# A change to a kernel

A Trainium2 kernel in raw Bass. Each change is traced through the code before it is run; then its result is given, and at the end why.

## The inputs

From the reference program:

~~~python
D_MODEL = 1024
BATCH = 1
SEQ = 256
DEPTH = 1
N_MEM = 256
HEAD_DIM = 64
FOX_HEADS = D_MODEL // HEAD_DIM
FOX_W = FOX_HEADS * HEAD_DIM
SB_HEADS = D_MODEL // HEAD_DIM
SB_W = SB_HEADS * HEAD_DIM
LRU_W = D_MODEL
LRU_BLOCKS = D_MODEL // HEAD_DIM
LRU_BW = LRU_W // LRU_BLOCKS
LRU_CONV = 4
LRU_C = 8.0
MEM_HEADS = 4
MEM_HD = D_MODEL // MEM_HEADS
MEM_W = MEM_HEADS * MEM_HD
N_BRANCH = 4
BRANCH_W = D_MODEL
D_FF = ((8 * D_MODEL // 3 + 255) // 256) * 256
FFN_CONV = 3
Q_BLOCK = 128
EPS = 1e-6
N_IN = 3 * FOX_W + FOX_HEADS + 2 * LRU_W + 3 * SB_W + MEM_W + N_BRANCH * D_MODEL
DEPTH_2 = 2
GRID_W = 64
CTX_LEN = 256
BRANCH_W_2 = 512
NA_HEADS = 8
NA_DH = BRANCH_W_2 // NA_HEADS
NA_WIN_R = 8
NA_WIN_C = 16
DA_HEADS = 4
DA_DH = 64
DA_VD = 2 * DA_DH
DA_QK = DA_HEADS * 2 * DA_DH
GM_GROUPS = 4
GM_CHUNK = 128
GM_GW = BRANCH_W_2 // GM_GROUPS
N_BRANCH_2 = 3
N_EXPERTS = 16
EC_CAPACITY = 2
EXPERT_FF = 1024
ROPE_THETA = 10000.0
ROPE_AXIS = DA_DH // 2
N_MOD = 6
def setup_inputs(seed=0):
    out = dict(first_inputs(seed))
    for name, value in second_inputs(seed + 1).items():
        if name != "x":
            out[name + "_2"] = value
    return out
def setup_inputs(seed=0):
    import zlib
    import numpy as np
    out = dict(_drawn_inputs(seed))
    spreads = {}
    factors = {'attn_norm_g': 5.416,
     'mem_norm_g': 8.0,
     'fox_q_norm_g': 8.0,
     'fox_k_norm_g': 8.0,
     'lru_conv_b': 4.619,
     'lru_b_a': 21.411,
     'lru_b_x': 8.0,
     'mem_q_norm_g': 8.0,
     'mem_k_norm_g': 8.0,
     'b_gate': 8.0,
     'ffn_norm_g': 4.198,
     'ffn_conv_b': 8.0,
     'g_norm1_2': 3.32,
     'g_norm2_2': 4.277,
     'na_rpb_2': 25.742,
     'da_lam_q1_2': 7.172,
     'da_lam_k1_2': 8.0,
     'da_lam_q2_2': 5.335,
     'da_lam_k2_2': 43.196,
     'da_subln_g_2': 25.078,
     'gm_ln_g_2': 5.86,
     'gm_ln_b_2': 8.0,
     'gm_b_s_2': 3.535}
    for name, (base, spread) in spreads.items():
        noise = np.random.default_rng([zlib.crc32(name.encode()), seed]).standard_normal(out[name].shape)
        drawn = base * np.exp(spread * noise) if base else spread * noise
        out[name] = jnp.asarray(drawn.astype(out[name].dtype))
    for name, factor in factors.items():
        out[name] = (out[name] * factor).astype(out[name].dtype)
    return out
~~~

## The kernel

This version passes the check below. Parts that the changes do not touch are left out, as marked.

~~~python
import math
from contextlib import ExitStack
import numpy as np
import concourse.bass as bass
from concourse import mybir
F32 = mybir.dt.float32
F32R = mybir.dt.float32r
ACT = mybir.ActivationFunctionType
ALU = mybir.AluOpType
AX = mybir.AxisListType
P = 128
D = 1024
DC = D // P
T = 256
TT = T // P
HD = 64
# ... lines 17 to 19 left out
LAYERS = 2
# ... lines 21 to 27 left out
EPS = 1e-6
# ... lines 29 to 35 left out
NB = 8
# ... lines 37 to 88 left out
    at = 22 * 4
# ... lines 90 to 100 left out
    for layer in range(LAYERS):
# ... lines 102 to 110 left out
def _block_places(layer):
    oldest = EXPERTS_AT[layer] // 2 % R
    pairs = [f"ring{((oldest + 1) // 2 + j) % 3}" for j in range(3)]
    if layer == 0:
        once, turn = ["hi", "far", *pairs, "near"], ["hi", "far", *pairs]
    else:
        once, turn = [*pairs, "hi", "far", "near", "a1", "spare"], [*pairs, "hi", "far", "a1"]
# ... lines 118 to 129 left out
SPLIT_AT = [p for p in range(PIECES) if RAW[p] == SPLIT]
SPLIT_NO = np.concatenate([[0], np.cumsum(RAW == SPLIT)])
GPS_LOW = np.zeros(PIECES + 64, bool)
def _mark_low():
    split = np.array(SPLIT_AT)
    block = 226
    layer = MIX_PIECES
# ... lines 137 to 140 left out
class Cursor:
# ... lines 142 to 148 left out
        self.turn = 0
# ... lines 150 to 155 left out
    def base(self, kind):
        return self.rounds.get(kind, 0)
# ... lines 158 to 176 left out
        self.ring, self.turn = list(banks), 0
# ... lines 178 to 185 left out
    def bank(self, g=None):
        return self.place(self.g if g is None else g)[0]
    def bank_use(self, k=0, g=None):
        v = self.place(self.g if g is None else g)[1] + k
        return v if self.i is None else v + self.i * self.banks_per
# ... lines 191 to 196 left out
def build(nc, a, out):
    ctx = ExitStack()
    with ctx:
        sb = lambda name, shape: ctx.enter_context(nc.sbuf_tensor(name, shape, F32))
        sem = lambda name: ctx.enter_context(nc.semaphore(name))
# ... lines 202 to 213 left out
        XT = sb("XT", [P, DC, 2 * T])
        par = sb("par", [P, N_PAR])
        MOD = sb("MOD", [P, LAYERS * MODC, 2])
        ada_par = sb("ada_par", [P, LAYERS * MODC + 2 * DC])
# ... lines 218 to 220 left out
        nvar = sb("nvar", [P, 4])
        idle = sb("idle", [P, 2])
        hvar = sb("hvar", [P, 4, 16])
        ps = ctx.enter_context(nc.psum_tensor("ps", [P, 8, 512], F32))
# ... lines 225 to 230 left out
        def p2(name, c=0, n=1):
            lo = PAR2[name][0] + c
            return par[:, lo:lo + n]
        ident = cst("ident")
# ... lines 235 to 238 left out
        def wk(at, *shape):
            n = int(np.prod(shape))
            v = WK[:, at:at + n]
            if len(shape) == 1:
                return v
            names = "abcd"[:len(shape)]
            return v.rearrange(f"p ({' '.join(names)}) -> p {' '.join(names)}",
                               **{x: s for x, s in zip(names[1:], shape[1:])})
# ... lines 247 to 252 left out
        bank_full = [sem(f"bank_full{b}") for b in range(NB)]
        bank_free = [sem(f"bank_free{b}") for b in range(NB)]
        block_landed = {name: sem(f"block_landed_{name}") for name in BLOCK_NAMES}
        second_half_landed = sem("second_half_landed")
        block_used = sem("block_used")
        stage_done = sem("stage_done")
        loads = sem("loads")
# ... lines 260 to 265 stand in the diff
        att_scores = sem("att_scores")
        att_nmax = sem("att_nmax")
        att_read = sem("att_read")
        att_exp = sem("att_exp")
        att_probs = sem("att_probs")
        att_turned = sem("att_turned")
# ... lines 272 to 287 left out
        norm_sd = sem("norm_sd")
# ... lines 289 to 292 left out
        rstd_ready = sem("rstd_ready")
# ... lines 294 to 352 left out
        def barrier(eng, cur):
            if cur.who == "act":
                ahead_of.append(cur.s)
            if cur.who == "pool":
                lows(eng, cur)
            eng.drain().then_inc(stage_done, 1)
            cur.stage += 1
            eng.wait_ge(stage_done, 4 * cur.stage)
        def split_hi(act, cur):
# ... lines 362 to 367 left out
            nc.scalar.activation(piece_hi[:, no % 4, :], ring[:, slot, at:at + PIECE], ACT.Copy).then_inc(hi_done[no % 4], 1)
# ... lines 369 to 399 left out
        def next_piece(eng, cur, n=1):
# ... lines 401 to 452 left out
        def idle_bank(pe, cur, n):
            b, used = cur.next_bank()
            if used:
                pe.wait_ge(bank_free[b], used)
            idle_products(pe, n, ps[:, b, 0:2 * P])
        def bank_parts(pe, cur, parts, turn=False):
            b = cur.bank()
            if cur.taken_before():
                pe.wait_ge(bank_free[b], cur.bank_use())
            for rows, at, n, pairs in parts:
                for k, (l, r) in enumerate(pairs):
                    if turn:
                        last = nc.tensor.transpose(ps[0:rows, b, at:at + n], l, r)
                    else:
                        last = nc.tensor.matmul(ps[0:rows, b, at:at + n], l, r,
                                                start=(k == 0), stop=(k == len(pairs) - 1))
            last.then_inc(bank_full[b], 1)
            cur.g += 1
        def read_bank(eng, cur, mine, op, piece=False):
            b = cur.bank()
            if mine:
                eng.wait_ge(bank_full[b], cur.bank_use(1))
                if piece:
                    eng.sem_inc(piece_used[cur.p % 4], 1)
                op(ps[:, b, :]).then_inc(bank_free[b], 1)
            cur.g += 1
            if piece:
                next_piece(eng, cur)
        def skip_fm(eng, cur, banks, kc=DC):
            for j in range(banks):
                read_bank(eng, cur, False, None, piece=(kc == DC or j % 2 == 1))
        def fm_banks(pe, cur, moving, n, banks, kc=DC, ready=None):
            for c in range(banks):
                b = cur.bank()
                if cur.taken_before():
                    pe.wait_ge(bank_free[b], cur.bank_use())
# ... lines 489 to 498 left out
                last.then_inc(bank_full[b], 1)
# ... lines 500 to 502 left out
        def tm_piece(pe, cur, t0, tt, j):
            banks = [cur.bank(cur.g + m) for m in range(tt)]
            hi, lo = piece_of(pe, cur)
            for m in range(tt):
                if j == 0 and cur.bank_use(0, cur.g + m) > 0:
                    pe.wait_ge(bank_free[banks[m]], cur.bank_use(0, cur.g + m))
# ... lines 509 to 513 left out
                if j == 3:
                    last.then_inc(bank_full[banks[m]], 1)
# ... lines 516 to 522 left out
        def copies(eng, who, cur, dst, banks, n, scale=1.0, func=None, tm=False, first=0, passed=0):
# ... lines 524 to 535 left out
        def split_x_act(act, cur, groups):
            for src_, hi in groups:
                nc.scalar.activation(hi, src_, ACT.Copy).then_inc(x_hi, 1)
# ... lines 539 to 544 left out
        SQ = wk(0, DC, 2 * T)
        RB = wk(4096, 2048)
        HF = SQ
        FG = wk(4608, 4, T)
        def skip_banks(cur, n):
            cur.g += n
# ... lines 551 to 571 left out
        def att_pe(pe, cur, at, also=lambda slot: None, idle_n=(0, 0)):
# ... lines 573 to 589 left out
            def turn(r, j):
# ... lines 591 to 641 left out
        def att_act(act, cur, steps, at, also=lambda slot: None):
# ... lines 643 to 658 left out
            def copy(r, j):
# ... lines 660 to 668 left out
                nc.scalar.activation(dst, src, ACT.Copy).then_inc(att_copied, 1)
            def save(r):
                act.wait_ge(att_y, CREDIT + base + r + 1)
                dst, src = at["save"](r)
                nc.scalar.activation(dst, src, ACT.Copy).then_inc(att_saved, 1)
# ... lines 674 to 693 left out
        def att_dve(dve, cur, steps, at, also=lambda slot: None):
# ... lines 695 to 759 left out
        QT, KT, VT = wk(6400, DC, T), wk(6400 + 2048, DC, T), wk(6400 + 4096, TT, D)
# ... lines 761 to 773 left out
        def turn_in_read(eng, who, cur, tiles, col0, behind=None):
# ... lines 775 to 784 left out
        SQ_TURN, SQ_OUT, SQ_DOWN, SQ_MIX, SQ_BACK = (
            (wk(at, DC, 2 * T), added) for at, added in ((8192, 5), (8192, 7), (1024, 7), (16640, 7), (0, 5)))
        def table(steps, func):
            steps(nc.scalar.activation(idle[:, 1:2], idle[:, 0:1], func))
        def square_act(act, cur, sq, n, c, *written):
            for g in written:
                act.wait_ge(bank_free[cur.bank(g)], cur.bank_use(1, g))
            nc.scalar.activation(sq[0][:, c, 0:n], XT[:, c, 0:n], ACT.Square).then_inc(sq_done, 1)
# ... lines 793 to 801 left out
        def norm_sums_pe(pe, cur, sq, n):
            sq, added = sq
            b, base = cur.bank(), cur.base("norm")
            if cur.taken_before():
                pe.wait_ge(bank_free[b], cur.bank_use())
            order = [*range(added, DC - 2), 0, *range(max(added, DC - 2), DC)]
            for i, c in enumerate(order):
                if c == 0:
                    pe.wait_ge(sq_sum, base + 1)
                else:
                    pe.wait_ge(sq_done, base * DC + c + 1)
                for m in range(n // P):
                    last = nc.tensor.matmul(ps[:, b, 2 * m:2 * m + 2], sq[:, c, m * P:(m + 1) * P], ones[:, 0:2],
                                            start=(i == 0 and m == 0), stop=(i == len(order) - 1 and m == n // P - 1))
            last.then_inc(bank_full[b], 1)
            cur.g += 1
            cur.add("norm", 1)
        def norm_spread_pe(pe, cur, n):
            b = cur.bank()
            if cur.taken_before():
                pe.wait_ge(bank_free[b], cur.bank_use())
            idle_products(pe, 2 if n > T else 3, ps[:, b, 0:2 * P])
            pe.wait_ge(rstd_ready, cur.base("rstd") + 1)
            for m in range(n // P):
                last = nc.tensor.transpose(ps[:, b, m * P:(m + 1) * P], nvar[:, m:m + 1].to_broadcast([P, P]), ident)
            last.then_inc(bank_full[b], 1)
            cur.g += 1
            cur.add("rstd", 1)
        def norm_hi_act(act, cur, c, st, shift, split):
# ... lines 831 to 833 left out
            if split and shift:
                nc.scalar.activation(AH[:, c, tok], HF[:, c, tok], ACT.Identity, bias=shift(c, st)).then_inc(x_hi, 1)
            elif split:
                nc.scalar.activation(AH[:, c, tok], HF[:, c, tok], ACT.Copy).then_inc(x_hi, 1)
            elif shift:
                nc.scalar.activation(HF[:, c, tok], HF[:, c, tok], ACT.Identity, bias=shift(c, st)).then_inc(hf_done, 1)
            cur.add("normed", 1)
            cur.add("x", 1 if split else 0)
        def main_norm_act(act, cur, steps, n, shift=None, split=True, streams=None):
            g = cur.g
            act.wait_ge(bank_free[cur.bank(g)], cur.bank_use(1, g))
            nc.scalar.activation(nvar[:, 0:n // P], nvar[:, 0:n // P], ACT.Sqrt).then_inc(norm_sd, 1)
            skip_banks(cur, 1)
            b = cur.bank()
            act.wait_ge(bank_full[b], cur.bank_use(1))
            if n > T:
                nc.scalar.activation(RB[:, 0:T], ps[:, b, 0:T], ACT.Copy).then_inc(rb_half, 1)
            nc.scalar.activation(RB[:, n - T:n], ps[:, b, n - T:n], ACT.Copy).then_inc(bank_free[b], 1)
            skip_banks(cur, 1)
            for c in range(DC):
                for st in range(streams or n // T):
                    norm_hi_act(act, cur, c, st, shift, split)
        def norm_product_dve(dve, cur, c, st, gain):
            tok = slice(st * T, (st + 1) * T)
            nc.vector.scalar_tensor_tensor(HF[:, c, tok], XT[:, c, tok], gain(c, st), RB[:, tok], ALU.mult, ALU.mult)                .then_inc(normed, 1)
        def norm_low_dve(dve, cur, c, st, shift):
# ... lines 860 to 864 left out
            else:
                nc.vector.tensor_tensor(AL[:, c, tok], HF[:, c, tok], f32(AH[:, c, tok]), ALU.subtract).then_inc(x_lo, 1)
            cur.add("x", 1)
        def main_norm_dve(dve, cur, steps, n, gain, shift=None, split=True, streams=None, between=lambda: None):
            tiles = n // P
            read_bank(dve, cur, True, lambda bank: nc.vector.tensor_scalar(
                nvar[:, 0:tiles], bank[:, 0:2 * tiles].rearrange("p (m t) -> p m t", t=2)[:, :, 0],
                1.0 / D, EPS, ALU.mult, ALU.add))
            dve.wait_ge(norm_sd, cur.base("sd") + 1)
            nc.vector.reciprocal(nvar[:, 0:tiles], nvar[:, 0:tiles]).then_inc(rstd_ready, 1)
            between()
            b, use = cur.bank(), cur.bank_use(1)
            skip_banks(cur, 1)
            if n > T:
                dve.wait_ge(rb_half, cur.base("rb") + 1)
                cur.add("rb", 1)
            else:
                dve.wait_ge(bank_free[b], use)
            streams = range(streams or n // T)
            for c in range(DC):
                for st in streams:
                    norm_product_dve(dve, cur, c, st, gain)
                    if n > T and c == 0 and st == 0:
                        dve.wait_ge(bank_free[b], use)
                if split and c > 0:
                    for st in streams:
                        norm_low_dve(dve, cur, c - 1, st, shift)
            if split:
                for st in streams:
                    norm_low_dve(dve, cur, DC - 1, st, shift)
            cur.add("sd", 1)
# ... lines 896 to 900 left out
        def norm_ready(pe, cur, n, streams=None):
# ... lines 902 to 906 left out
        def first_banks(pe, cur, moving, n, ready):
            gs, pieces = [cur.g + j for j in range(3)], []
            for g in gs:
                if cur.bank_use(0, g) > 0:
                    pe.wait_ge(bank_free[cur.bank(g)], cur.bank_use(0, g))
                pieces.append(piece_of(pe, cur))
            idle_products(pe, 5, ps[:, cur.bank(gs[0]), 0:2 * P])
            for k in range(DC):
                ready(k)
                at = slice(k * P, (k + 1) * P)
                for g, (hi, lo) in zip(gs, pieces):
                    last = three(ps[:, cur.bank(g), 0:n], (hi[:, at], lo[:, at]), moving(k), k == 0, k == DC - 1)
                    if k == DC - 1:
                        last.then_inc(bank_full[cur.bank(g)], 1)
            cur.g += 3
        HEADS_OUT = wk(0, 4, D)
# ... lines 923 to 940 left out
        def head_norm_pe(pe, cur, h, pieces=0, piece=lambda j: None, between=lambda: None, late=None):
            g = cur.g + (TT if pieces else 0)
            b, use = cur.bank(g), cur.bank_use(0, g)
            tiles = [(j, m, m - cols.start, sq) for j, (_, sq, cols, _, _) in enumerate(h["parts"]) for m in range(cols.start, cols.stop)]
            for n, (j, m, at, sq) in enumerate(tiles):
                if n < pieces:
                    piece(n)
                if n == 0:
                    pe.wait_ge(bank_free[b], use)
# ... lines 950 to 954 left out
            last.then_inc(bank_full[b], 1)
# ... lines 956 to 960 left out
            for c in range(h["chunks"]):
                if late and c == ROWS_AHEAD:
                    cur.g = late_banks(cur, g, late)
                if h["width"] < P:
                    rows = lambda m: HEADS_OUT[:, m, c * P:(c + 1) * P]
                else:
                    rows = lambda m: hvar[:, m, c * P // h["width"] * 2:c * P // h["width"] * 2 + 1].to_broadcast([P, P])
# ... lines 968 to 970 left out
        def head_norm_act(act, cur, steps, h, after_squares=lambda: None, ahead=lambda: None, between=lambda: None, late=None):
# ... lines 972 to 977 left out
            act.wait_ge(bank_free[cur.bank()], cur.bank_use(1))
            nc.scalar.activation(r, r, ACT.Sqrt).then_inc(norm_sd, 1)
# ... lines 980 to 984 left out
        def qk_written(eng, cur, behind=0):
            for g in (cur.g - behind - 2, cur.g - behind - 1):
                eng.wait_ge(bank_free[cur.bank(g)], cur.bank_use(1, g))
        def head_norm_dve(dve, cur, steps, h, ahead=lambda: None, between=lambda: None, late=None):
# ... lines 989 to 996 left out
            dve.wait_ge(norm_sd, cur.base("sd") + 1)
# ... lines 998 to 1002 left out
            else:
                nc.vector.reciprocal(r, r).then_inc(norm_r, 1)
# ... lines 1005 to 1028 left out
        def v_pe(pe, cur, kv=0):
# ... lines 1030 to 1042 left out
        def v_read(eng, who, cur, h, passed=0):
# ... lines 1044 to 1052 left out
        def forget_dve(dve, cur, steps):
# ... lines 1054 to 1056 left out
            dve.wait_ge(bank_free[cur.bank(cur.g - 1)], cur.bank_use(1, cur.g - 1))
# ... lines 1058 to 1082 left out
        def fox_pe(pe, cur, also):
# ... lines 1084 to 1092 left out
            def turn(r):
# ... lines 1094 to 1204 left out
        def sb_pe(pe, cur):
# ... lines 1206 to 1215 left out
            def turn(r):
# ... lines 1217 to 1305 left out
        def sb_piece_read(eng, who, cur, i):
            if i < 2 * DC:
                dst, scale = ((QT, HD ** -0.5), (KT, 1.0))[i // DC]
# ... lines 1309 to 1401 left out
        def merge_pe(pe, cur, branches, kc, n, ada=None):
# ... lines 1403 to 1421 left out
        def mix_hi_act(c, n):
            nc.scalar.activation(AH[:, c, 0:n], MIXT[:, c, 0:n], ACT.Copy).then_inc(mix_hi, 1)
# ... lines 1424 to 1429 left out
        def merge_act(act, cur, branches, kc, n, y, bias):
            yh, _ = y_split(kc, n)
            for i in range(branches):
                for h in range(2):
                    act.wait_ge(gate_used, cur.base("merge") + 1 + h + i * 2)
                    if h == 0:
                        nc.scalar.activation(yh, y[:, i, :, 0:n], ACT.Copy).then_inc(y_hi, 1)
# ... lines 1437 to 1445 left out
                    for j in range(4):
                        read_bank(act, cur, False, None, piece=(kc == DC or j % 2 == 1))
                        if last and j > 0:
                            act.wait_ge(bank_free[cur.bank(cur.g - 2)], cur.bank_use(1, cur.g - 2))
                            mix_hi_act(3 + j, n)
            cur.add("merge", 2 * branches + 1)
        def merge_dve(dve, cur, steps, branches, kc, n, y, ada=None):
# ... lines 1453 to 1462 left out
            for i in range(branches):
                dve.wait_ge(y_hi, cur.base("y") + 1 + i)
                nc.vector.tensor_tensor(yl, y[:, i, :, 0:n], f32(yh), ALU.subtract).then_inc(y_lo, 1)
                for h in range(2):
# ... lines 1467 to 1469 left out
                    dve.wait_ge(bank_free[cur.bank(cur.g - 1)], cur.bank_use(1, cur.g - 1))
# ... lines 1471 to 1486 left out
        def out_act(act, cur, n, sq):
            g = cur.g
            act.wait_ge(bank_free[cur.bank(g - 1)], cur.bank_use(1, g - 1))
# ... lines 1490 to 1495 left out
        def out_dve(dve, cur, n, gain=None):
# ... lines 1497 to 1515 left out
        def up_loop(eng, cur, tile_, steps=None, per=0):
# ... lines 1517 to 1527 left out
        def up_dve(dve, cur, steps):
# ... lines 1529 to 1531 left out
            def tile_(n):
# ... lines 1533 to 1537 left out
                for j in range(2):
# ... lines 1539 to 1549 left out
                    dve.wait_ge(bank_full[cur.bank(g)], cur.bank_use(1, g))
# ... lines 1551 to 1568 left out
        def down_read(eng, cur, read, behind=None):
# ... lines 1570 to 1653 left out
        def wide_piece_pe(pe, cur, tt, part):
            hi, lo = piece_of(pe, cur)
            for m in range(tt):
                g = cur.g + m // 2
                if part == 0 and m % 2 == 0 and cur.bank_use(0, g) > 0:
                    pe.wait_ge(bank_free[cur.bank(g)], cur.bank_use(0, g))
# ... lines 1660 to 1664 left out
                if part == 1 and m % 2 == 1:
                    last.then_inc(bank_full[cur.bank(g)], 1)
# ... lines 1667 to 1684 left out
        def rope_pe(pe, cur, i, piece_g):
            x, _, _ = qk3(i, T)
            pe.wait_ge(bank_free[cur.bank(piece_g)], cur.bank_use(1, piece_g))
            bank_parts(pe, cur, [(P, 0, T, [(cst("swap"), x[:, i % BC, 0:T])])])
        def rope_dve(dve, cur, steps, i):
            x = qk3(i, T)[0][:, i % BC, 0:T]
            b, use = cur.bank(), cur.bank_use(1)
            read_bank(dve, cur, True, lambda bank: nc.vector.tensor_tensor(ROT, bank[:, 0:T], cst("sin"), ALU.mult))
            steps(nc.vector.tensor_tensor(x, x, cst("cos"), ALU.mult))
            dve.wait_ge(bank_free[b], use)
# ... lines 1695 to 1703 left out
        def proj3_act(act, cur, slot, nq):
# ... lines 1705 to 1708 left out
            if slot < 2 * BC:
                x, n, scale = qk3(slot, nq)
                copies(act, "act", cur, lambda j: x[:, j, 0:n], 1, n, scale, first=slot % BC)
        def proj3_dve(dve, cur, steps, slot, nq, lam_init):
# ... lines 1713 to 1717 left out
            if slot < 2 * BC:
                x, n, scale = qk3(slot, nq)
# ... lines 1720 to 1743 left out
        def lam_start_dve(dve):
            nc.vector.tensor_tensor(lamp, p2("lam_q", 0, 2), p2("lam_k", 0, 2), ALU.mult).then_inc(lam_prod, 1)
        def lam_dve(dve, cur, steps, lam_init, g):
            dve.wait_ge(bank_free[cur.bank(g)], cur.bank_use(1, g))
# ... lines 1748 to 1756 left out
        def gmlp_pe(pe, cur, tt, layer, lam_init):
# ... lines 1758 to 1769 left out
            for m in range(tt):
                g = cur.g - tt
                pe.wait_ge(bank_free[cur.bank(g)], cur.bank_use(1, g))
                bank_parts(pe, cur, [(P, c * P, P, [(GU[:, m, c * P:(c + 1) * P], ident)]) for c in range(BC)], turn=True)
            cur.add("ln", tt)
        def gmlp_act(act, cur, steps, tt, layer, lam_init):
            for m in range(tt):
                nc.scalar.activation(GV[:, m, :], GV[:, m, :], ACT.Gelu_apprx_tanh).then_inc(gelu_done, 1)
            def after_squares():
# ... lines 1779 to 1782 left out
                nc.scalar.activation(var, var, ACT.Sqrt).then_inc(ln_sd, 1)
            head_norm_act(act, cur, steps, da_norm(tt * P, lam_init), after_squares=after_squares)
            split_ahead(act, cur)
        def gmlp_dve(dve, cur, steps, tt, layer, lam_init):
# ... lines 1787 to 1791 left out
            nc.vector.tensor_scalar(var, var, EPS, None, ALU.add).then_inc(ln_var, 1)
# ... lines 1793 to 1842 left out
        def route_pe(pe, cur, st, ada):
# ... lines 1844 to 1847 left out
            if cur.taken_before():
                pe.wait_ge(bank_free[b], cur.bank_use())
# ... lines 1850 to 1867 left out
            last.then_inc(bank_full[b], 1)
            cur.add("hf", st * DC)
            pe.wait_ge(bank_free[b], logits_read)
# ... lines 1871 to 1907 left out
        def route_act(act, cur, steps, st):
            tt = 2 * st
            skip_banks(cur, 1)
            for i, (m, h) in enumerate(row_order(tt)):
# ... lines 1912 to 1918 left out
                if h == 1:
                    act.wait_ge(bank_free[cur.bank(cur.g - 1)], cur.bank_use(1, cur.g - 1))
                    nc.scalar.activation(H2_HI[:, m, :], H2[m], ACT.Copy).then_inc(h2_hi, 1)
# ... lines 1922 to 1944 left out
        def route_dve(dve, cur, steps, st, ada):
# ... lines 1946 to 1956 left out
            dve.wait_ge(bank_full[cur.bank(g)], cur.bank_use(1, g))
# ... lines 1958 to 1969 left out
            rows = 32 * st
            b, use = cur.bank(), cur.bank_use(1)
            dve.wait_ge(bank_full[b], use)
            row = ps[0:rows, b, 0:T]
            for j in range(CAP // 8):
                steps(nc.vector.max(TOP[0:rows, j, :], row))
                ins = nc.vector.match_replace(LEFT[0:rows, :], TOP[0:rows, j, :], row, -1.0)
                if j == 0:
                    ins.then_inc(bank_free[b], 1)
                    dve.wait_ge(bank_free[b], use)
# ... lines 1980 to 1986 left out
            nc.vector.tensor_scalar(PLACE[0:rows, :], PLACE[0:rows, :], -1.0, None, ALU.add).then_inc(placed, 1)
            if ada:
                ada_dve(dve, cur, 1, 15)
            dve.wait_ge(bank_full[cur.bank()], cur.bank_use(1))
# ... lines 1991 to 1999 left out
            dve.sem_inc(bank_free[cur.bank()], 1)
# ... lines 2001 to 2007 left out
            for b in range(NB):
                dve.wait_ge(bank_full[b], cur.used(b))
# ... lines 2010 to 2087 left out
        def experts_act(act, cur, st, layer):
            e0 = cur.base("moe")
            def save(e):
                act.wait_ge(moe_y, e0 + e + 1)
                for s in range(st):
                    ins = save_expert(e, s, 1, lambda to, of: nc.scalar.activation(to, of, ACT.Copy))
                ins.then_inc(moe_saved[1], 1)
            for e in range(EXPERTS):
# ... lines 2096 to 2105 left out
                nc.scalar.activation(HIDT, ps[:, 4 + e % 2, :].rearrange("p (c s) -> p c s", c=4), ACT.Copy).then_inc(moe_copied, 1)
# ... lines 2107 to 2130 left out
            save(EXPERTS - 1)
            add(EXPERTS - 1)
            cur.add("moe", EXPERTS)
            split_ahead(dve, cur)
        def scatter_pe(pe, cur, st):
            for c in range(DC):
# ... lines 2137 to 2143 stand in the diff
                        tok = slice(s * T, (s + 1) * T)
                        ins = nc.vector.scalar_tensor_tensor(XT[:, c, tok], bank[:, tok], MOD[:, layer * MODC + 5 * DC + c, s:s + 1],
# ... lines 2146 to 2163 stand in the diff
        LOADS["ln"] = [LOADS["par"][l] + 4 for l in range(LAYERS)]
        block = ctx.enter_context(nc.Block())
        ended = []
        OUT_DONE = [17, 25]
        @block.sync
        def _(sp):
            def load(t, j):
                sp.dma_start(ring[:, j, :], a["stream"][one(t)].rearrange("a p w -> (a p) w")).then_inc(landed[j], 16)
            sp.dma_start(const[:, 0:P], a["const"][:, 0:P]).then_inc(first_loads, 16)
            sp.dma_start(XIN_TM[:, 0:2, :], a["x"].rearrange("a (m p) d -> p (a m) d", p=P)).then_inc(first_loads, 16)
            sp.dma_start(XIN_TM[:, 2:4, :], a["mem"].rearrange("a (m p) d -> p (a m) d", p=P)).then_inc(first_loads, 16)
            sp.dma_start(const[:, P:], a["const"][:, P:]).then_inc(const_load, 16)
            for j in range(R):
                load(j, j)
            def one_load(t):
                q = 2 * (t - R) + 1
                sp.wait_ge(piece_used[q % 4], q // 4 + 1)
                load(t, t % R)
            def run(t, end):
                turns = (end - t) // LOAD_TURN
                with sp.Fori(0, turns) as i:
                    for j in range(LOAD_TURN):
                        q = 2 * (t + j - R) + 1
                        sp.wait_ge(piece_used[q % 4], i * (LOAD_TURN // 2) + (q // 4 + 1))
# ... lines 2188 to 2190 left out
            def wait_block_used(layer, b):
                done = EXPERTS * layer + b // EXPERT_BLOCKS
                part = b % EXPERT_BLOCKS // 2
                if b % 2 == 0:
                    sp.wait_ge(block_used, 3 * done + part + 1)
                else:
                    sp.wait_ge((moe_h, moe_g, moe_y)[part], done + 1)
            def wait_ring_used(layer, name):
                for slot in (2 * int(name[4]), 2 * int(name[4]) + 1):
# ... lines 2200 to 2202 left out
                    sp.wait_ge(piece_used[q % 4], q // 4 + 1)
            def load_block(layer, b):
                name = BLOCK_AT[layer][b]
                words = a["blocks"][layer, b]
                if name == "spare":
                    sp.dma_start(spare_context, words[:, 0:WORDS].rearrange("p (k t) -> p k t", k=DC)).then_inc(block_landed[name], 16)
                    sp.dma_start(spare_const, words[:, WORDS:BLOCK]).then_inc(second_half_landed, 16)
                elif halved(layer, b):
                    sp.dma_start(block_place(name)[:, 0:WORDS], words[:, 0:WORDS]).then_inc(block_landed[name], 16)
                    sp.dma_start(block_place(name)[:, WORDS:BLOCK], words[:, WORDS:BLOCK]).then_inc(second_half_landed, 16)
                else:
                    sp.dma_start(block_place(name), words).then_inc(block_landed[name], 16)
            def blocks(layer):
                first = [0, 1, 5, 2, 3, 4] if layer == 0 else [0, 1, 2, 3, 4, 6, 7, 5]
                for b in first:
                    name = BLOCK_AT[layer][b]
                    if name == "hi":
                        sp.wait_ge(stage_done, 4 * OUT_DONE[layer])
                    if name == "near":
                        sp.wait_ge(h2_lo, (4, 6)[layer])
# ... lines 2223 to 2228 left out
            run(R, EXPERTS_AT[0] // 2)
            blocks(0)
            for t in range(EXPERTS_AT[0] // 2, EXPERTS_AT[0] // 2 + R):
                name = f"ring{t % R // 2}"
                wait_block_used(0, max(b for b in range(BLOCKS) if BLOCK_AT[0][b] == name))
# ... lines 2234 to 2239 stand in the diff
            pe.wait_ge(first_loads, 16 * 3)
            turn_in_pe(pe, cur, XIN_TM, range(4))
            pe.wait_ge(const_load, 16)
            norm_sums_pe(pe, cur, SQ_TURN, 2 * T)
            barrier(pe, cur)
            norm_spread_pe(pe, cur, 2 * T)
            qk_pe(pe, cur, ready=norm_ready(pe, cur, 2 * T, streams=1))
            head_norm_pe(pe, cur, fox_norm, 4, lambda j: tm_piece(pe, cur, 0, TT, j),
                         between=lambda: [tm_piece(pe, cur, 0, TT, j) for j in (0, 1)],
                         late=lambda: [tm_piece(pe, cur, 0, TT, j) for j in (2, 3)])
# ... lines 2250 to 2264 left out
            head_norm_pe(pe, cur, mem_norm, 4, lambda j: tm_piece(pe, cur, T, TT, j), between=lambda: v_pe(pe, cur, T))
# ... lines 2266 to 2272 left out
            norm_sums_pe(pe, cur, SQ_OUT, T)
            barrier(pe, cur)
            norm_spread_pe(pe, cur, T)
# ... lines 2276 to 2283 left out
            norm_sums_pe(pe, cur, SQ_DOWN, 2 * T)
            barrier(pe, cur)
            for layer in range(LAYERS):
                n = T if layer == LAYERS - 1 else 2 * T
                norm_spread_pe(pe, cur, 2 * T)
# ... lines 2289 to 2310 left out
                norm_sums_pe(pe, cur, SQ_MIX, n)
                barrier(pe, cur)
                assert cur.stage == OUT_DONE[layer], cur.stage
                norm_spread_pe(pe, cur, n)
                route_pe(pe, cur, n // T, ada=layer == 0)
                barrier(pe, cur)
                cur.set_ring(range(NB))
# ... lines 2318 to 2329 stand in the diff
            cur = Cursor("act")
            steps = Steps(act, act_step)
            turn_in_read(act, "act", cur, range(4), 0, behind=lambda c: square_act(act, cur, SQ_TURN, 2 * T, c - 1, c - 1) if c else None)
            square_act(act, cur, SQ_TURN, 2 * T, DC - 1, DC - 1)
            steps(nc.scalar.activation(idle[:, 0:1], XT[:, 0, 0:1], ACT.Copy, scale=0.0))
            for _ in range(AHEAD):
                split_hi(act, cur)
            table(steps, ACT.Sqrt)
            barrier(act, cur)
            main_norm_act(act, cur, steps, 2 * T, streams=1)
            qk_read(act, "act", cur, beside=lambda c: norm_hi_act(act, cur, c, 1, None, True), behind=lambda: None,
                    forget=lambda: skip_banks(cur, 1), gates=lambda: forget_act(act, cur, steps))
# ... lines 2342 to 2348 left out
            nc.scalar.activation(CS[:, :, 0:2], ada_par[:, LAYERS * MODC:].rearrange("p (k s) -> p k s", k=DC), ACT.Silu)\
                .then_inc(cs_ready, 1)
            table(steps, ACT.Exp)
# ... lines 2352 to 2365 left out
            table(steps, ACT.Exp)
            barrier(act, cur)
            att_act(act, cur, steps, mem_att)
            table(steps, ACT.Sigmoid)
# ... lines 2370 to 2374 left out
            table(steps, ACT.Sqrt)
            barrier(act, cur)
            main_norm_act(act, cur, steps, T)
# ... lines 2378 to 2381 left out
            table(steps, ACT.Sqrt)
            barrier(act, cur)
            for layer in range(LAYERS):
                n = T if layer == LAYERS - 1 else 2 * T
                shift = lambda c, s: MOD[:, layer * MODC + c, s:s + 1]
                main_norm_act(act, cur, steps, 2 * T, shift=shift)
                proj2_read(act, "act", cur, n)
                table(steps, ACT.Exp)
# ... lines 2390 to 2405 left out
                table(steps, ACT.Sigmoid)
# ... lines 2407 to 2410 left out
                table(steps, ACT.Sqrt)
                cur.set_ring(range(6) if layer == 0 else range(NB))
                barrier(act, cur)
                main_norm_act(act, cur, steps, n, shift=lambda c, s: MOD[:, layer * MODC + 3 * DC + c, s:s + 1], split=False)
                table(steps, ACT.Exp)
                route_act(act, cur, steps, n // T)
                barrier(act, cur)
# ... lines 2418 to 2435 stand in the diff
            steps = Steps(dve, dve_step)
            turn_in_read(dve, "dve", cur, range(4), 0)
            barrier(dve, cur)
            def first_lows():
                for _ in range(AHEAD):
                    split_lo(dve, cur)
            gain = lambda c, s: p1("attn_g" if s == 0 else "mem_g", c)
            main_norm_dve(dve, cur, steps, 2 * T, gain, streams=1, between=first_lows)
            qk_read(dve, "dve", cur, beside=lambda c: second_chunk_dve(dve, cur, c, gain, None),
                    behind=lambda: second_chunk_dve(dve, cur, DC, gain, None),
# ... lines 2446 to 2470 left out
            main_norm_dve(dve, cur, steps, T, lambda c, s: p1("ffn_g", c))
# ... lines 2472 to 2478 left out
            for layer in range(LAYERS):
                n = T if layer == LAYERS - 1 else 2 * T
                lam_init = 0.8 - 0.6 * float(np.exp(-0.3 * layer))
                gain, shift = lambda c, s: gmod[:, c, s:s + 1], lambda c, s: MOD[:, layer * MODC + c, s:s + 1]
                main_norm_dve(dve, cur, steps, 2 * T, gain, shift=shift)
# ... lines 2484 to 2509 left out
                main_norm_dve(dve, cur, steps, n, lambda c, s: gmod[:, c, s:s + 1], split=False)
                if layer == 0:
                    ada_dve(dve, cur, 1, 8)
                route_dve(dve, cur, steps, n // T, ada=layer == 0)
                barrier(dve, cur)
# ... lines 2515 to 2529 stand in the diff
        def _(pool):
            cur = Cursor("pool")
            steps = Steps(pool, pool_step)
            for signal in looped:
                pool.sem_inc(signal, CREDIT)
# ... lines 2535 to 2562 left out
            for layer in range(LAYERS):
                n = T if layer == LAYERS - 1 else 2 * T
# ... lines 2565 to 2586 left out
                route_pool(pool, cur, n // T)
                barrier(pool, cur)
                n_loads += 4
                if layer < LAYERS - 1:
                    pool.dma_start(par[:, 0:N_PAR2], a["par2"][layer + 1]).then_inc(loads, 16)
                    n_loads += 1
# ... lines 2593 to 2601 stand in the diff
def _rows(w):
    return w.reshape(-1, P, w.shape[1]).transpose(1, 0, 2)
def _stream(x):
    parts = []
    blocks = np.zeros((LAYERS, BLOCKS, P, BLOCK), np.float32)
    def put(w):
# ... lines 2608 to 2626 left out
    f0 = 3 * D + HEADS
    g0 = f0 + 6 * D
    fm(w_in, 0, 2 * D)
    tm(w_in, 2 * D, 3 * D)
    fm(w_in, f0, f0 + 2 * D)
    fm(w_in, f0 + 2 * D, f0 + 4 * D)
    tm(w_in, f0 + 4 * D, f0 + 5 * D)
    fm(x["w_mem_kv"][0], 0, D)
    fm(w_in, f0 + 5 * D, f0 + 6 * D)
    tm(x["w_mem_kv"][0], D, 2 * D)
    for n in range(4):
        for h in range(2):
            for j, w, at in ((0, w_in, g0 + n * D), (1, w_in, g0 + n * D), (2, x["w_branch"][0, n], 0), (3, x["w_branch"][0, n], 0)):
# ... lines 2640 to 2642 left out
    fm(x["w_out"][0], 0, D)
# ... lines 2644 to 2646 left out
    fm(x["w_down"][0], 0, D)
    for l in range(LAYERS):
        w = x["w_in_2"][l]
        for at, f in ((0, fm), (4, fm), (1, tm), (5, fm), (2, fm), (3, wide), (7, wide), (6, wide)):
# ... lines 2651 to 2654 left out
        for n in range(3):
            for h in range(2):
                lo = 8 * BW + n * D + h * 512
# ... lines 2658 to 2660 left out
        fm(x["w_out_2"][l], 0, D)
# ... lines 2662 to 2664 left out
        for e in range(EXPERTS):
            for i, name in enumerate(("w_e1_2", "w_e3_2", "w_e2_2")):
# ... lines 2667 to 2671 left out
    at = 0
# ... lines 2673 to 2774 left out
~~~

## The check

Each version is built for the chip and then run in the instruction-level simulator with its race detector on. The run must end, and the outputs must be finite and agree with the reference within bounds. A version can fail by a data race, a semaphore race, a deadlock, NaN or inf, wrong values, a read of memory that it has not written, or a refusal by the build. The simulator fills memory that was never written with NaN and refuses most reads of bytes that still belong to an earlier tile. The race detector takes semaphore waits and drains, with what follows from them, as order. Queue order serves between TensorE's matmuls and transposes, except in the row-tile case below; on another engine it does not order a compute instruction's write after an earlier compute instruction's read, whatever the distance. It also counts as data races, when nothing orders them, two engines on one PSUM bank and 32-partition quadrant, reads included; two matmuls from different row tiles of one tiling mode into one bank and quadrant; and two Pool instructions in which different Q7 cores both read or both write the same 16 partitions, the cores being counted from each operand's start partition. A wait on an engine's compute instruction covers its earlier compute instructions. Most reads of SBUF or PSUM bytes last written under another tensor's name are refused, padding included.

## Change 1, to the kernel above

~~~diff
--- before.py
+++ after.py
@@ -260,6 +260,9 @@
         first_loads = sem("first_loads")
         const_load = sem("const_load")
         stored = sem("stored")
+        gained = sem("gained")
+        rows_act = sem("rows_act")
+        rows_dve = sem("rows_dve")
         act_step = sem("act_step")
         dve_step = sem("dve_step")
         pool_step = sem("pool_step")
@@ -2137,7 +2140,7 @@
                 bank_parts(pe, cur, [(P, s * T, T, [(YE[:, s, 1, c * P:(c + 1) * P], GT[:, s, 3, :])])
                                      for s in range(st)])
             cur.add("back", 24)
-        def scatter_dve(dve, cur, st, layer):
+        def scatter_dve(dve, cur, st, layer, behind=lambda c: None):
             for c in range(DC):
                 def op(bank, c=c):
                     for s in range(st):
@@ -2146,18 +2149,53 @@
                                                              XT[:, c, tok], ALU.mult, ALU.add)
                     return ins
                 read_bank(dve, cur, True, op)
+                behind(c)
             cur.add("back", 24)
         OUT = wk(8192, TT, D)
-        def turn_out_pe(pe, cur):
+        GAINED = wk(4096, DC, T)
+        NORMS = 3 + 2 * LAYERS
+        def turn_out_pe(pe, cur, h):
+            pe.wait_ge(gained, 4 * (h + 1))
             for m in range(TT):
-                for h in range(2):
-                    bank_parts(pe, cur, [(P, c * P, P, [(HF[:, 4 * h + c, m * P:(m + 1) * P], ident)])
-                                         for c in range(4)], turn=True)
-        def turn_out_act(act, cur):
-            for m in range(TT):
-                for h in range(2):
-                    read_bank(act, cur, True, lambda bank, m=m, h=h: nc.scalar.activation(
-                        OUT[:, m, h * 512:(h + 1) * 512], bank, ACT.Copy))
+                bank_parts(pe, cur, [(P, c * P, P, [(GAINED[:, 4 * h + c, m * P:(m + 1) * P], ident)])
+                                     for c in range(4)], turn=True)
+        def gain_dve(dve, c, g, cur):
+            dve.wait_ge(bank_free[cur.bank(g)], cur.bank_use(1, g))
+            nc.vector.tensor_scalar(GAINED[:, c, :], XT[:, c, 0:T], p2("g_final", c), None, ALU.mult).then_inc(gained, 1)
+        def final_dve(dve, cur):
+            g0 = cur.g
+            def behind(c):
+                if c > 0:
+                    gain_dve(dve, c - 1, g0 + c - 1, cur)
+            scatter_dve(dve, cur, 1, LAYERS - 1, behind)
+            gain_dve(dve, DC - 1, cur.g - 1, cur)
+            g = cur.g
+            skip_banks(cur, 5)
+            b, use = cur.bank(g + 2), cur.bank_use(1, g + 2)
+            dve.wait_ge(bank_full[b], use)
+            nc.vector.tensor_scalar(nvar[:, 0:TT], ps[:, b, 0:2 * TT].rearrange("p (m t) -> p m t", t=2)[:, :, 0],
+                                    1.0 / D, EPS, ALU.mult, ALU.add).then_inc(bank_free[b], 1)
+            dve.wait_ge(norm_sd, cur.base("sd") + 1)
+            nc.vector.reciprocal(nvar[:, 0:TT], nvar[:, 0:TT]).then_inc(rstd_ready, 1)
+            dve.wait_ge(rstd_ready, NORMS)
+            for h, at in enumerate((g + 1, g + 4)):
+                dve.wait_ge(bank_full[cur.bank(at)], cur.bank_use(1, at))
+                nc.vector.tensor_scalar(OUT[:, 1, h * 512:(h + 1) * 512], ps[:, cur.bank(at), :], nvar[:, 1:2], None,
+                                        ALU.mult).then_inc(rows_dve, 1)
+        def final_act(act, cur, steps):
+            for c in range(DC):
+                skip_banks(cur, 1)
+                square_act(act, cur, SQ_BACK, T, c, cur.g - 1)
+            table(steps, ACT.Sqrt)
+            g = cur.g
+            skip_banks(cur, 5)
+            act.wait_ge(bank_free[cur.bank(g + 2)], cur.bank_use(1, g + 2))
+            nc.scalar.activation(nvar[:, 0:TT], nvar[:, 0:TT], ACT.Sqrt).then_inc(norm_sd, 1)
+            act.wait_ge(rstd_ready, NORMS)
+            for h, at in enumerate((g, g + 3)):
+                act.wait_ge(bank_full[cur.bank(at)], cur.bank_use(1, at))
+                nc.scalar.activation(OUT[:, 0, h * 512:(h + 1) * 512], ps[:, cur.bank(at), :], ACT.Copy,
+                                     scale=nvar[:, 0:1]).then_inc(rows_act, 1)
         LOADS = {"start": 1, "cum_out": 2, "cum_in": 4, "lru_w": 5, "ctx": 6}
         LOADS["par"] = [7 + 5 * l for l in range(LAYERS)]
         LOADS["nab"] = [LOADS["par"][l] + 1 for l in range(LAYERS)]
@@ -2234,6 +2272,12 @@
                 one_load(t)
             run(EXPERTS_AT[0] // 2 + R, EXPERTS_AT[1] // 2)
             blocks(1)
+            rows = out.rearrange("a (m p) d -> p (a m) d", p=P)
+            sp.wait_ge(rows_act, 2)
+            sp.dma_start(rows[:, 0, :], OUT[:, 0, :]).then_inc(stored, 16)
+            sp.wait_ge(rows_dve, 2)
+            sp.dma_start(rows[:, 1, :], OUT[:, 1, :]).then_inc(stored, 16)
+            sp.wait_ge(stored, 32)
         @block.tensor
         def _(pe):
             cur = Cursor("pe")
@@ -2318,12 +2362,13 @@
                 experts_pe(pe, cur, n // T, layer)
                 barrier(pe, cur)
                 scatter_pe(pe, cur, n // T)
-                norm_sums_pe(pe, cur, SQ_BACK, n)
-                barrier(pe, cur)
-            norm_spread_pe(pe, cur, T)
-            barrier(pe, cur)
-            turn_out_pe(pe, cur)
-            barrier(pe, cur)
+                if layer == LAYERS - 1:
+                    turn_out_pe(pe, cur, 0)
+                    norm_sums_pe(pe, cur, SQ_BACK, n)
+                    turn_out_pe(pe, cur, 1)
+                else:
+                    norm_sums_pe(pe, cur, SQ_BACK, n)
+                    barrier(pe, cur)
             ended.append((cur.stage, cur.p, cur.g))
         @block.scalar
         def _(act):
@@ -2418,18 +2463,15 @@
                 cur.set_ring(range(NB))
                 experts_act(act, cur, n // T, layer)
                 barrier(act, cur)
-                for c in range(DC):
-                    skip_banks(cur, 1)
-                    square_act(act, cur, SQ_BACK, n, c, cur.g - 1)
-                table(steps, ACT.Sqrt)
-                barrier(act, cur)
-            main_norm_act(act, cur, steps, T, split=False)
-            barrier(act, cur)
-            turn_out_act(act, cur)
-            barrier(act, cur)
+                if layer == LAYERS - 1:
+                    final_act(act, cur, steps)
+                else:
+                    for c in range(DC):
+                        skip_banks(cur, 1)
+                        square_act(act, cur, SQ_BACK, n, c, cur.g - 1)
+                    table(steps, ACT.Sqrt)
+                    barrier(act, cur)
             ended.append((cur.stage, cur.p, cur.g))
-            act.dma_start(out.rearrange("a (m p) d -> p (a m) d", p=P), OUT).then_inc(stored, 16)
-            act.wait_ge(stored, 16)
         @block.vector
         def _(dve):
             cur = Cursor("dve")
@@ -2515,15 +2557,13 @@
                 cur.set_ring(range(NB))
                 experts_dve(dve, cur, n // T, layer)
                 barrier(dve, cur)
-                scatter_dve(dve, cur, n // T, layer)
-                if layer + 1 < LAYERS:
+                if layer == LAYERS - 1:
+                    final_dve(dve, cur)
+                else:
+                    scatter_dve(dve, cur, n // T, layer)
                     dve.wait_ge(loads, 16 * LOADS["par"][layer + 1])
                     gmod_dve(dve, steps, "g1", 6 * (layer + 1) + 1)
-                barrier(dve, cur)
-            main_norm_dve(dve, cur, steps, T, lambda c, s: p2("g_final", c), split=False)
-            barrier(dve, cur)
-            skip_banks(cur, 4)
-            barrier(dve, cur)
+                    barrier(dve, cur)
             ended.append((cur.stage, cur.p, cur.g))
             assert len(set(ended)) == 1, ended
         @block.gpsimd
@@ -2593,9 +2633,8 @@
                     pool.wait_ge(loads, 16 * n_loads)
                 barrier(pool, cur)
                 squares_pool(pool, cur, steps, SQ_BACK, n)
-                barrier(pool, cur)
-            barrier(pool, cur)
-            barrier(pool, cur)
+                if layer < LAYERS - 1:
+                    barrier(pool, cur)
             assert cur.stage == ended[0][0], (cur.stage, ended)
 def _chunks(v):
     return v.reshape(-1, P).T
~~~

### Trace

1. Hunks in order.
- Semaphores `gained`, `rows_act` and `rows_dve` are added.
- `scatter_dve` gains a `behind(c)` hook after each bank read.
- `GAINED = wk(4096, DC, T)` and `NORMS` appear. `turn_out_pe` takes `h`, waits for `gained` and transposes `GAINED`. `turn_out_act` goes, and `gain_dve`, `final_dve` and `final_act` come. They touch XT, nvar, OUT and five banks after the scatter.
- SP takes over the store, in two DMAs on `stored`.
- PE in the last layer runs half 0, then norm sums, then half 1, with the later barriers and the norm spread gone.
- ACT, DVE and Pool lose the matching final barriers. ACT loses the output DMA.

2. Bank numbers. Let scatter start at g0 and g = g0+8. PE takes g0..g0+7 for scatter, then g (m=0,h=0), g+1 (m=1,h=0), g+2 (sums), g+3 (m=0,h=1) and g+4 (m=1,h=1). ACT reads `(g, g+3)` into `OUT[:, 0]`, and DVE reads `(g + 1, g + 4)` into `OUT[:, 1]`. Both take `g` after eight advances. The assignment matches rows and halves.

3. Do the `ended` tuples agree? PE advances 8+2+1+2 = 13. ACT advances eight times by one, then 5. DVE does eight `read_bank`, then 5. None of the four engines has a last-layer barrier after the scatter barrier; Pool keeps one only for `layer < LAYERS - 1`. The stages agree, and no wait of 4·stage is left short.

4. Bank reuse. The ring has eight banks, so g lands on the bank of c=0, g+1 on c=1, and so on to g+4 on c=4. `bank_parts` waits for `bank_free[b]` at `bank_use()`, which DVE's scatter read of that chunk raises. For g+2, `norm_sums_pe` has the same wait, met by DVE's read of c=2. No PE write enters a bank and quadrant still being read. ACT on g and DVE on g+1 are in different banks, as are g+3 and g+4.

5. `gain_dve` by hand. At c=0 the hook does nothing. At c=1, after the read of bank g0+1, it calls `gain_dve(0, g0)`, which waits for `bank_free` of g0 at use 1, raised by the DVE instruction that wrote XT chunk 0. At c=4 it gains chunk 3, making `gained` 4. At c=7 it gains chunk 6. The trailing call uses `cur.g - 1` = g0+7 for chunk 7, giving 8. The Vector page warns that a same-engine read after write needs a semaphore; this wait supplies it.

6. Can PE and DVE block each other? PE issues all eight scatter banks before it waits for `gained` 4. DVE reaches 4 once c=4 is read, with PE's scatter already issued. The sums need `sq_done` from ACT, which waits only for DVE's scatter frees, and `sq_sum` from Pool. The second half needs 8, which DVE reaches before its wait on bank g+2. DVE then waits for `bank_full` of g+2, frees it, and waits for `norm_sd`. ACT waits for exactly that free, takes the root and raises `norm_sd`. There is no cycle.

7. `NORMS` = 3 + 2·2 = 7. `rstd_ready` rises once per `main_norm_dve`: the first norm, the FFN norm, then two in each of two layers, which is 6. The reciprocal in `final_dve` makes 7. The head norm's printed reciprocal raises `norm_r` instead. So 7 means the final reciprocal is complete. DVE waits for it before reading `nvar[:, 1:2]` and ACT before `nvar[:, 0:1]`. A total of 6 cannot let either through early.

8. nvar ordering. DVE writes it with the increment of `bank_free[b]`, ACT's root waits for that, and the reciprocal waits for `norm_sd` at `base("sd") + 1`. The earlier PE transposes of nvar belong to the mix norm, which barriers separate from here. The old `norm_spread_pe` reader is gone along with its `rstd_ready` wait, so nothing needs that spread.

9. Could a wait on bank g+2's `bank_free` be met by a wrong increment? Scatter c=2 gives v and the nvar read gives v+1. ACT's square of chunk 2 waits for v; the v+1 increment needs the norm sums, which need all squares, so it comes later. Both increments are DVE's.

10. Memory in WK. SQ_BACK spans 0..4095 words, GAINED 4096..6143 and OUT 8192..10239, so these three are disjoint. The question is GAINED against PE's scatter operands `YE` and `GT`: chunk 0 is written while PE may still read them for c=2..7. Formerly that region was written (as RB) only after a barrier. The definitions of YE and GT are left out, so an overlap can be neither shown nor excluded. SQ_BACK, also written during scatter, shows only that 0..4095 is clear of them. This stays the largest open point.

11. OUT against the same operands: ACT first writes OUT after `bank_full` of g, on a PE transpose issued after all scatter matmuls. DVE does so after `bank_full` of g+2 and then g+1. The completed PE instruction covers earlier PE reads, so OUT is ordered wherever YE lies.

12. Values. Formerly HF was XT·gain·rstd, transposed. Now XT·gain is transposed, which puts tokens on partitions, and the result is multiplied by that token's rstd. The sums' columns 2m hold tile m's tokens on partitions, and the strided read takes column 0 of each pair. nvar column m therefore belongs to row m of OUT. The product is the same apart from rounding.

13. Operand rules. The DVE output read has one PSUM tensor and an SBUF pointer scalar. ACT's Copy reads PSUM with a `[P, 1]` scale; the ScalarE page allows scale as a per-partition pointer. Transposes of GAINED are fp32 to fp32, filling 4·128 = 512 columns, exactly one bank. `g_final` comes from par, loaded for this layer and read under that name before.

14. Accumulation bits: the first sums matmul has `start` in bank g+2 only, and no other group is open there. Transposes in g+1 and g+3 use other banks.

15. Store. SP waits for `rows_act` 2, covering both ACT halves, and for `rows_dve` 2 likewise. The DMAs read disjoint rows; `stored` 32 is the full sum, so no partial count passes. The old ACT DMA on `stored` is removed. SP's preceding loads depend on expert progress, not on the tail, so SP reaches these waits.

16. Pool: `squares_pool` still runs, then ends. Its only tail consumer is PE's `sq_sum` wait, which stands on its own without the barrier. Three extra semaphores fit unless the hidden total is near the limit; it cannot be formed from the printed lines.

17. Weighing: counts, banks, stages, nvar and the store all close. The riskiest new access is the early write of GAINED at 4096 during scatter; its chunk reads by PE are closed by `pe.wait_ge(gained, 4 * (h + 1))`, while freedom from YE and GT rests on omitted lines. If it fails, a data race there is the likeliest form. The forecast is a pass.

Verdict before the run: it passes the check (chance of passing: 82 in 100).

### Result

The version passed the check. It also gave the right result on a Trainium2 chip.

## Why change 1 passed

A near version failed with a data race:

~~~text
RaceCondition: Single-core race (core 0)
READ(nvar) without proper synchronization with prior op WRITE(nvar) which is DVE instruction #1517, but this READ is only synchronized with DVE instructions through #1514.
Prior Instruction I-21715 : DVE TensorScalarPtr wait:S[bank_full2]>=64 out=[dt.float32@nvar_set:[[4, 128], [1, 2]]] in=[dt.float32@ps_set+1024:[[4096, 128], [2, 2]], 0.0009765625, 0.000001] op0=AluOpType.mult reverse0=False op1=AluOpType.add reverse1=False apply_transpose=False is_tensor_scalar_addr=False is_scalar_tensor_tensor=False is_tensor_tensor_scan=False negate_second_output=False  update:S[bank_free2]++1
[cut]
~~~

From that version to this one:

~~~diff
--- before.py
+++ after.py
@@ -2176,5 +2176,5 @@
             nc.vector.tensor_scalar(nvar[:, 0:TT], ps[:, b, 0:2 * TT].rearrange("p (m t) -> p m t", t=2)[:, :, 0],
                                     1.0 / D, EPS, ALU.mult, ALU.add).then_inc(bank_free[b], 1)
-            dve.wait_ge(norm_sd, NORMS)
+            dve.wait_ge(norm_sd, cur.base("sd") + 1)
             nc.vector.reciprocal(nvar[:, 0:TT], nvar[:, 0:TT]).then_inc(rstd_ready, 1)
             dve.wait_ge(rstd_ready, NORMS)
~~~

The delicate place is the in-place chain on `nvar`. DVE writes mean plus EPS there and raises `bank_free[b]`. ACT waits for that and takes the root with `.then_inc(norm_sd, 1)`. DVE then runs `nc.vector.reciprocal(nvar[:, 0:TT], nvar[:, 0:TT])`. The printed line that keeps it right is `dve.wait_ge(norm_sd, cur.base("sd") + 1)`: the target is the count after this very root, so the wait carries DVE's write, ACT's root and then the reciprocal.

The near version waited for `NORMS`, which is 3 + 2·2 = 7. That is the right total for `rstd_ready`: six `main_norm_dve` calls plus this one. But `norm_sd` is also raised by every `head_norm_act`. Six main norms plus one head norm already make 7, so the old wait could be met before the last root. The message fits: the prior write is the DVE `TensorScalarPtr` #1517 with `update:S[bank_free2]++1`, and the read is ordered only through #1514. The reader is not named; likely it is the reciprocal. The deciding rule is the check's: a same-engine read after write on VectorE needs a semaphore wait or an explicit drain between; the Trainium skill's VectorE page likewise warns that its per-op DRAIN does not make it safe. The message applies the same rule.

`GAINED` over words 4096 to 6143 raised no race with the left-out `YE` and `GT`.

The trace in hindsight. The forecast was right. Step 8 decided it, by following `nvar` through `bank_free[b]`, `norm_sd` and `rstd_ready`. It named the target `base("sd") + 1` but did not count the head norms' increments of `norm_sd`, which is where the near version broke; step 7 counted only `rstd_ready`, correctly 7. Step 10 left open whether `GAINED` overlaps `YE` or `GT`; the run reports no race there, so that doubt is settled for the checker. Step 16 left the semaphore total open; the build accepted it. Steps 10 and 16 rested on left-out lines.

To carry over. When a change adds one more use of a shared semaphore and waits for a total, count every instruction that raises that semaphore, head norms as well as main norms. A total that is right for `rstd_ready` can be already met on `norm_sd`, leaving a VectorE read after write on the same bytes unordered.
